# A change to a kernel

A Trainium2 kernel in raw Bass. Each change is traced through the code before it is run; then its result is given, and at the end why.

## The inputs

From the reference program:

~~~python
D_MODEL = 1024
BATCH = 1
SEQ = 512
DEPTH = 2
CTX_LEN = 256
GRID_W = 64
D_MIX = D_MODEL
D_CONV = D_MIX // 2
CONV_WIDTH = 31
H_MLSTM = 4
D_MLSTM = D_MIX - D_CONV
HD_MLSTM = D_MLSTM // H_MLSTM
MLSTM_CHUNK = 64
N_GATES = 4
EVEN_IN = 2 * D_CONV + 4 * D_MLSTM + N_GATES * H_MLSTM
D_POOL = D_MIX // 4
POOL_WINDOWS = (2, 4, 8, 16)
POOL_GROUP = D_POOL // len(POOL_WINDOWS)
HEAD_DIM = 128
N_Q_HEADS = (D_MIX - D_POOL) // HEAD_DIM
N_KV_HEADS = 2
Q_PER_KV = N_Q_HEADS // N_KV_HEADS
D_Q = N_Q_HEADS * HEAD_DIM
D_KV = N_KV_HEADS * HEAD_DIM
ODD_IN = D_POOL + D_Q + 2 * D_KV
Q_BLOCK = 128
ROPE_THETA = 10000.0
D_FF = 256 * ((8 * D_MODEL // 3 + 255) // 256)
FFN_CONV_WIDTH = 3
N_EVEN = (DEPTH + 1) // 2
N_ODD = DEPTH // 2
EPS = 1e-6
ADA_STD = 0.5
kernel_name = 'hybrid_conv_mlstm_pool_gqa_dit_block'
~~~

The reference program's inputs, by name, type and shape:

~~~text
x: float32 [1, 512, 1024]
c: float32 [1, 1024]
ctx: float32 [1, 256, 1024]
c_ctx: float32 [1024]
ada_w: float32 [2, 1024, 6144]
ada_b: float32 [2, 6144]
mix_pre_g: float32 [2, 1024]
mix_post_g: float32 [2, 1024]
ffn_pre_g: float32 [2, 1024]
ffn_post_g: float32 [2, 1024]
ffn_w_in: float32 [2, 1024, 5632]
ffn_conv_w: float32 [2, 3, 2816]
ffn_w_out: float32 [2, 2816, 1024]
even_w_in: float32 [1, 1024, 3088]
even_w_out: float32 [1, 1024, 1024]
conv_dw_w: float32 [1, 31, 512]
conv_ln_g: float32 [1, 512]
conv_ln_b: float32 [1, 512]
mlstm_gate_b: float32 [1, 4, 4]
mlstm_norm_g: float32 [1, 512]
odd_w_in: float32 [1, 1024, 1536]
odd_w_out: float32 [1, 1024, 1024]
pool_w: float32 [1, 4, 64, 64]
pool_scale: float32 [1, 256]
q_norm_g: float32 [1, 128]
k_norm_g: float32 [1, 128]
~~~

## The kernel

This version passes the check below. Parts that the changes do not touch are left out, as marked.

~~~python
from collections import namedtuple
from contextlib import ExitStack
import numpy as np
import concourse.bass as bass
from concourse import mybir
F32 = mybir.dt.float32
F32R = mybir.dt.float32r
ALU = mybir.AluOpType
ACT = mybir.ActivationFunctionType
AX = mybir.AxisListType
P = 128
D = 1024
KD = D // P
LAT = 512
CTX = 256
T = LAT + CTX
NT = T // P
NL = LAT // P
# ... lines 19 to 27 left out
N_Q, N_KV = 6, 2
WINDOWS = (2, 4, 8, 16)
FFN_GROUPS = (8, 8, 6)
SEGS = {T: ((0, LAT), (LAT, T)), LAT: ((0, LAT),)}
# ... lines 32 to 41 left out
class Steps:
    def __init__(self, eng, sem):
        self.eng, self.sem, self.count, self.reg, self.per, self.first = eng, sem, 0, None, 0, 0
# ... lines 45 to 52 left out
    def loop(self, reg, per):
        self.reg, self.per, self.first = reg, per, self.count
    def end(self, trips):
        assert self.count - self.first == self.per, (self.count - self.first, self.per)
        self.count = self.first + self.per * trips
# ... lines 58 to 60 left out
def plan():
    order = [("cond", 1, 0), ("vec", 1, 0), ("xt", 1, 0), ("ada", 1, 0), ("conv", 4, 2), ("gate", 1, 2), ("qkov", 7, 2),
             ("turned", 2, 0), ("o", 1, 2), ("mlstm", 2, 0), ("out0", 1, KD)]
    for l in range(2):
        if l:
            order += [("in1", 4, 2), ("kin", 1, 2), ("vin", 1, 2), ("att", 2, 0), ("out1", 1, KD)]
        for g, size in enumerate(FFN_GROUPS):
# ... lines 68 to 97 left out
SEGMENTS = (((0, 0, 1, None), (0, 1, 3, FIRST), (1, 0, 1, SECOND), (1, 1, 3, THIRD), (2, 0, 1, FOURTH), (2, 1, 2, None)),
            ((0, 0, 1, None), (0, 1, FFN_GROUPS[0] // 2 - 1, None))
            + tuple((g, 0, size // 2, None) for g, size in enumerate(FFN_GROUPS) if g))
# ... lines 101 to 104 left out
def mlstm_steps():
    steps, e = [], 0
    for s in ORDER:
# ... lines 108 to 111 left out
        steps.append([(e + n, x) for n, x in enumerate(of_tile)])
# ... lines 113 to 119 left out
ITEMS = [("S", 0, q) for q in range(6)]
ITEMS += [("X", h - 1, 0) if q == "X" else ("S", h, q) for h in range(1, HEADS) for q in (0, 1, 2, 3, 4, 5, "X")]
PAIRS = {"out0": (2, 0, 1, 3), "out1": (1, 2, 0, 3)}
def build(nc, a, out):
    U, G, N_GRANULES = plan()
    TOK = token_stages()
    ctx = ExitStack()
    with ctx:
        used = {}
        def sem(name):
            if name not in used:
                used[name] = ctx.enter_context(nc.semaphore(name))
            return used[name]
# ... lines 133 to 135 left out
        def place(name, shape, dt=F32, offset=None):
            size = int(np.prod(shape[1:])) * (2 if dt == mybir.dt.bfloat16 else 4)
            if offset is None:
                offset = at[0]
                at[0] += (size + 31) // 32 * 32
                assert at[0] <= top, (name, at[0] - top)
            assert offset + size <= top, name
            return nc.alloc_sbuf_tensor_at(name, shape, dt, offset=offset)
# ... lines 144 to 171 left out
        A0 = at[0]
# ... lines 173 to 203 left out
        hid = place("hid", [P, 8, T], offset=A0 + 24576)
        xn = [place(f"xn{b}", [P, D], offset=SCR + 4096 * b) for b in range(2)]
        tb = [place(f"tb{b}", [P, KD, P], offset=A0 + 18432 + 24576 * b) for b in range(2)]
        junk = place("junk", [P, 512], offset=A0 + 22528)
        junk_x = place("junk_x", [P, D], mybir.dt.bfloat16, offset=A0 + 47104)
        junk_0 = place("junk_0", [P, D], offset=H0)
        gates = [place("gates00", [P, 2, D], offset=A0), place("gates01", [P, 2, D], offset=ADA),
                 place("gates10", [P, 1, D], offset=ADA + 1024), place("gates11", [P, 1, D], offset=ADA + 5120)]
        ada_0 = place("ada_0", [P, 6, KD, 2 * P], offset=A0)
        ada_p1 = place("ada_p1", [P, 2, 2, 256], offset=W_EDGE)
        h_32 = [place(f"h_32{k}", [P, T], offset=H0 + (KD + k) * T * 4) for k in range(KD)]
        xT = place("xT", [P, KD, T], offset=A0 + 49152)
        vrows = place("vrows", [P, 6, P], offset=W_LO + 3 * 4096)
        ada_c = place("ada_c", [P, 4, 512], offset=A0 + 36864)
        ada_acc = place("ada_acc", [P, 512], offset=SCR + 6176)
        ada_d = place("ada_d", [P, 512], offset=SCR + 8224)
        ada_r = place("ada_r", [P, 512], offset=SCR + 8192)
        sums_last = [place("sums_last0", [P, 512], offset=(U0 + 3 * U_LEN * 4 + 31) // 32 * 32),
                     place("sums_last1", [P, 512], offset=W_EDGE + 1024 + (U_LEN * 4 + 31) // 32 * 32)]
        sums_even = [[ada_c[:, 2 * q + e, :] for e in range(2)] for q in range(2)]
        ada_e = place("ada_e", [P, 2, 512], offset=W_EDGE)
        sums_of = [ada_acc[:, :], ada_d[:, :]]
        sums_beside = {"out0": [[ada_s[:, e, x_, :] for x_ in range(2)] for e in range(2)], "down00": [sums_of, [ada_e[:, x_, :] for x_ in range(2)]]}
        inb = place("inb", [P, 8, LAT], offset=A0)
# ... lines 228 to 234 stand in the diff
        rotw = place("rotw", [P, P], offset=A0 + 32768)
        icnt = place("icnt", [P, 2, LAT], offset=A0 + 34304)
        poolw = place("poolw", [P, 2, P], offset=A0 + 38400)
        PW = LAT + 16
        pu = place("pu", [P, 2, PW], offset=A0 + 39424)
        ps2 = place("ps2", [P, 2, PW], offset=A0 + 43648)
        ps4 = place("ps4", [P, 2, PW], offset=A0 + 47872)
        asq = place("asq", [P, 2, T], offset=A0 + 52096)
        adiag = place("adiag", [P, 2, T], offset=A0 + 58240)
        swapped = place("swapped", [P, 2, 2, LAT], offset=A0 + 74624)
        rot_gain = small[:, 8:10]
        rt1 = place("rt1", [P, 2, LAT], offset=A0 + 64384)
        ptile = place("ptile", [P, 2, T], offset=A0 + 68480)
        pT = place("pT", [P, 2, T], offset=A0 + 74624)
        acol = place("acol", [P, 36], offset=ADA)
        arow = place("arow", [P, 24, 4], offset=ADA + 256)
        acc = ctx.enter_context(nc.psum_tensor("acc", [P, 2, 2, 2 * 512], F32))
        m_dram = nc.dram_tensor("m_rows", (2, HEADS, T), F32, kind="Internal").ap()
        g_dram = nc.dram_tensor("g_rows", (6, D), F32, kind="Internal").ap()
        ada0_in = [sem(f"ada0_in{q}") for q in range(8)]
        ada0_sums, ada0_rows, ada0_cols = sem("ada0_sums"), sem("ada0_rows"), sem("ada0_cols")
        x_in = [sem(f"x_in{j}") for j in range(NT)]
        ada1_sums, ada1_cols, mods0 = sem("ada1_sums"), sem("ada1_cols"), sem("mods0")
        raw_full = [sem("raw_full0"), sem("raw_full1")]
# ... lines 259 to 271 left out
        def psum_free(eng, u, i=0):
            eng.wait_ge(set_free[u % 2], u // 2 + 1 + i)
# ... lines 274 to 344 left out
        def load_vectors(eng, first, end):
            for q in range(first, end):
# ... lines 347 to 356 left out
        def load_token(sp, name, w, first, k):
# ... lines 358 to 360 left out
            sp.dma_start(raw[:, n % 2].rearrange("p (k a) c -> p k (a c)", k=2),
                         w[:, first + 2 * pair_of(name, g):first + 2 * pair_of(name, g) + 2, 512 * a:512 * a + 512]
# ... lines 363 to 369 left out
        def _(sp):
            sp.dma_start(ident[:, :], a["identity"]).then_inc(sem("ident_in"), 16)
            for s, name in enumerate(("c", "c_ctx")):
# ... lines 373 to 378 left out
            def load_ada_0(first, end):
                for pos in range(first, end):
# ... lines 381 to 398 left out
            for part in range(2):
                n = G["gate"] + part
                sp.wait_ge(low, n + 3)
                for q, (dst, src) in enumerate(((0, 4), (4, 12), (32, 0), (36, 8))):
# ... lines 403 to 434 left out
            def load_beside(name, w, first, order):
                seq, l, cols = BESIDE[name]
                for what, k in order:
                    if what == "k":
                        load_token(sp, name, w, first, k)
# ... lines 440 to 450 left out
            for l in range(2):
                if l:
# ... lines 453 to 466 left out
                    load_unit(sp, G["vin"], w, 1280)
# ... lines 468 to 480 left out
                for g, off, count, chunks in SEGMENTS[l]:
                    first, name, w = firsts[g], f"down{l}{g}", w_ffn_out[l]
                    if chunks:
# ... lines 484 to 492 left out
                        for j, c in enumerate(chunks):
                            load_ada(sp, c.seq, 1, c.per_cols * i + c.cols, i, c.per_seq)
                            if last:
                                for k in (2 * j, 2 * j + 1):
                                    load_token(sp, name, w, first, k)
                            else:
                                load_up(g, off + count, j)
                    elif ahead:
# ... lines 501 to 518 left out
                    if name in BESIDE:
                        load_beside(name, w, first, (("c", 0), ("k", 4), ("k", 5), ("c", 1), ("k", 6), ("k", 7)))
                    else:
                        for k in range(begun, FFN_GROUPS[g]):
                            load_token(sp, name, w, first, k)
# ... lines 524 to 561 left out
        def product(pe, u, n, rhs, ready, segs=SEGS[T], i=0, ada=None, of=None, halves=(0, 1), amid=None, apart=True):
            s = u % 2
            psum_free(pe, u, i)
            passes = [(seg,) for seg in reversed(segs)] if apart else [segs]
            for e, spans in enumerate(passes):
                for part in range(2):
# ... lines 568 to 570 left out
                    for kk in range(4):
# ... lines 572 to 574 left out
                        for m in halves:
                            c = slice(m * P, (m + 1) * P)
                            for q, (w, x_) in enumerate(((w_hi, rhs[0]), (w_hi, rhs[1]), (w_lo, rhs[0]))):
# ... lines 578 to 585 left out
        def first_products(pe, u, n, rhs, segs, ready, between):
            for e, (t0, t1) in enumerate(segs):
                for x in range(2):
                    s = (u + x) % 2
                    if not e:
                        psum_free(pe, u + x)
                    for part in range(2):
# ... lines 593 to 597 left out
                        for kk in range(4):
                            k = 4 * part + kk
                            for m in range(2):
                                c = slice(m * P, (m + 1) * P)
                                for q, (w, x_) in enumerate(((0, rhs[0]), (0, rhs[1]), (1, rhs[0]))):
# ... lines 603 to 616 left out
        def token_step(pe, name, lhs, a, g, j):
            half, m_ = TOK[name].half, G[name] + a * TOK[name].half + g
            for kk in range(2):
                k = 2 * pair_of(name, g) + kk
                for q, (w, x_) in enumerate(((w_hi, lhs[0]), (w_lo, lhs[0]), (w_hi, lhs[1]))):
# ... lines 622 to 627 left out
        def last_tile(pe, name, lhs, j):
            half = TOK[name].half
            for c in range(2):
                if c:
                    pe.wait_ge(tile_free, TOK[name].tiles + 3)
                for g in range(half):
                    m_ = G[name] + half + g
                    for kk in range(2):
                        k = 2 * pair_of(name, g) + kk
                        for q, (w, x_) in enumerate(((w_hi, lhs[0]), (w_lo, lhs[0]), (w_hi, lhs[1]))):
# ... lines 638 to 641 left out
        def token_products(pe, name, lhs, ready, freed=None, amid=None, begun=False):
            t, d, n = TOK[name], U[name], G[name]
            nt, half = t.nt, t.half
            if not freed and not begun:
                psum_free(pe, d)
            for a in range(2):
                if a and t.edge:
                    for j in range(nt):
# ... lines 650 to 652 left out
                        elif j >= 2:
# ... lines 654 to 696 left out
        def _(pe):
            def always(k):
                pass
            def transpose(dst, src, rows_=P):
                return nc.tensor.transpose(dst, src, ident[0:rows_, 0:rows_])
# ... lines 702 to 708 left out
            psum_free(pe, U["cond"])
# ... lines 710 to 712 left out
            psum_free(pe, u)
            psum_free(pe, U["vec"])
            def turn_vectors():
                pe.wait_ge(sem("vec_in"), 16 * N_VECTORS)
                for b, (n, col) in enumerate(((92, 0), (84, 92), (66, 176), (66, 242), (124, 308))):
# ... lines 718 to 739 left out
            def ada_1_cols():
                pe.wait_ge(ada1_sums, 1)
                psum_free(pe, v)
# ... lines 743 to 779 left out
            psum_free(pe, u)
            pe.wait_ge(sem("rows_ready"), 1)
            for x_, row in enumerate((5, 0, 3, 4)):
# ... lines 783 to 786 left out
            for j in range(NT):
                if j == 3:
                    u += 1
                    psum_free(pe, u)
# ... lines 791 to 793 left out
            def conv_mean():
                psum_free(pe, U["mlstm"])
                pe.wait_ge(sem("conv_done"), 1)
                for t in range(4):
                    for (t0, t1), c in zip(SEGS[T], (HALF, U_CTX)):
# ... lines 799 to 823 left out
            for z, (kind, hd, q) in enumerate(ITEMS):
# ... lines 825 to 827 left out
                if z >= 2:
                    was, of, q_ = ITEMS[z - 2]
                    if was == "S":
                        pe.wait_ge(sem("p_ready"), 16 * of + STEPS[q_][-1][0] + 1)
                    else:
                        pe.wait_ge(sem("merged_ready"), of + 1)
                elif not z:
# ... lines 835 to 837 left out
                if kind == "S":
                    for t0, t1 in (SEGS[T] if ORDER[q] >= NL else SEGS[LAT]):
# ... lines 840 to 853 left out
                if not z:
                    pe.wait_ge(sem("ln_sq_summed"), 1)
                    for t0, t1 in SEGS[T]:
                        last = nc.tensor.matmul(acc[:, 1, 1, t0:t1], ones[:, :], ln_sq[0][:, t0:t1], start=True, stop=True)
                    last.then_inc(sem("ln_var"), 1)
                    psum_free(pe, U["mlstm"] + 1)
# ... lines 860 to 873 left out
            def ffn(l, edge, tokens):
                segs, nt = SEGS[tokens], tokens // P
# ... lines 876 to 906 left out
            def keys_turned(m):
                pe.wait_ge(sem("asq_ready"), N_Q + m + 1)
                for j in range(NT):
                    to = bank(own, m, 1)[:, j * P:(j + 1) * P] if j < 4 else bank(other, 1, 1)[:, (2 * m + j - 4) * P:(2 * m + j - 3) * P]
                    last = transpose(to, asq[:, m, j * P:(j + 1) * P])
                last.then_inc(sem("asq_used"), 1)
            def heads_01():
                q = TOK["down02"].chain + NT
                pe.wait_ge(t_ready, KD + q)
                pe.wait_ge(t_other, q)
                pe.wait_ge(sem("rotw_in"), 16)
                nc.tensor.matmul(bank(own, 0, 1)[:, 0:2], rotw[:, :], vec1[:, 82:84], start=True, stop=True)
                squares_turned(0, other)
            def heads_23():
                pe.wait_ge(sem("gain_taken"), 1)
                squares_turned(1, own)
            def heads_45():
                psum_free(pe, U["vin"])
                pe.wait_ge(sem("sums_taken"), 1)
                squares_turned(2, other)
            product(pe, U["in1"] + 2, G["in1"] + 4, h, always, segs=SEGS[LAT], amid=heads_01)
            product(pe, U["in1"] + 3, G["in1"] + 6, h, always, segs=SEGS[LAT], amid=heads_23)
            tile_wait("down02", 2)
            pe.wait_ge(sem("sums_taken"), 2)
            product(pe, U["kin"], G["kin"], h, always, amid=heads_45)
            def scores(n):
# ... lines 933 to 946 stand in the diff
            pe.wait_ge(low, n + 6)
            pe.wait_ge(sem("sums_taken"), 3)
            for j in range(NT):
                c = slice((j % 4) * 256, (j % 4) * 256 + 256)
                for k in range(KD):
                    slot = (n + k // 4) % 4
                    for q, (w, x) in enumerate(((w_hi, h_hi), (w_hi, h_lo), (w_lo, h_hi))):
                        last = nc.tensor.matmul(acc[:, u % 2, j // 4, c], x[:, k, j * P:(j + 1) * P], w[:, slot, k % 4, :],
                                                start=(k == 0 and q == 0), stop=(k == KD - 1 and q == 2))
                if j == 3:
                    last.then_inc(sem("v_tiles"), 1)
                if j == NT - 1:
                    last.then_inc(unit_done, 1)
                if j == 0:
                    psum_free(pe, U["att"])
                    pe.wait_ge(sem("pooled"), 1)
                    for m in range(2):
                        last = nc.tensor.matmul(bank(own, m, 0), poolw[:, m, :], pu[:, m, 8:8 + LAT], start=True, stop=True)
                    last.then_inc(sem("pool_full"), 1)
                    keys_turned(0)
                if j == 1:
# ... lines 968 to 984 stand in the diff
                if hd >= 2 and i == 0:
                    pe.wait_ge(h_ready, HEADS + hd - 1)
                c = (hd % 2) * 512 + i * P
                for j in range(NT):
                    last = nc.tensor.matmul(acc[:, 1, 1, c:c + P], v1[:, j, (hd // 3) * HD:(hd // 3 + 1) * HD],
                                            pT[:, n % 2, j * P:(j + 1) * P], start=(j == 0), stop=(j == NT - 1))
# ... lines 991 to 1005 stand in the diff
                    for j in (n % 2, n % 2 + 2):
# ... lines 1007 to 1013 stand in the diff
            token_products(pe, "out1", h, lambda k: pe.wait_ge(h_ready, HEADS + k - 1) if k >= 2 else pe.wait_ge(sem("pool_low"), 1),
                           begun=True)
            ffn(1, "out1", LAT)
        @block.scalar
        def _(act):
            sa = Steps(act, sem("act_step"))
            mods_flat = mods[:, :, :, :, :].rearrange("p l c k s -> p l (c k) s")
            def take_high(n, i=0):
                if n >= N_GRANULES:
                    return
                act.wait_ge(raw_full[n % 2], loaded(n, i))
                dst = w_of(n)[0]
                nc.scalar.activation(dst, raw[:, n % 2], ACT.Copy).then_inc(high, 1)
            def unit_high(n, i=0):
                take_high(n, i)
                take_high(n + 1, i)
            def take_ada(l, u, c, i=0):
                bias = (vec0, vec1)[l]
                nv = len(c.vectors)
                for q in range(4):
                    t = 4 * c.cols + q + 4 * c.per_cols * i
                    at_ = 1008 + nv * q
                    dst = mods_flat[:, l, bass.ds(t, 1), :] if nv == 2 else mods_flat[:, l, bass.ds(t, 1), c.vectors[0]]
                    src = acc[:, u % 2, 0, at_:at_ + nv]
# ... lines 1038 to 1073 left out
            def token_part(name, a):
                t, n = TOK[name], G[name]
                for g in range(t.half):
                    granule_used(act, name, a * t.half + g)
                    take_high(n + a * t.half + g + 4)
            def edge(name, l, comp):
# ... lines 1080 to 1082 left out
                for g in range(name == "out0", half - 1):
                    granule_used(act, name, g)
                    take_high(n + g + 4)
# ... lines 1086 to 1088 left out
                take_high(n + half + 3)
                if on:
                    take_high(n + half + 4)
                nc.scalar.activation(mark[:, 5:6], eps[:, 0:1], ACT.Sqrt)
                act.wait_ge(y_eps, EDGES.index(name) + 1)
                for j in range(nt):
                    if j == nt - 1 and name == "down02":
                        for g in range(1, half):
                            granule_used(act, name, half + g)
                            take_high(n + half + g + 4)
                    q = t.chain + j
                    if not on and j == nt - 1:
                        for c, to in enumerate((ysq[:, j, 1:2], xsq[:, NT - 1:NT])):
                            act.wait_ge(sem("quarter_summed"), c + 1)
                            k = slice(512 + 256 * c, 768 + 256 * c)
# ... lines 1104 to 1114 left out
                    if j == nt - 1 and name != "down02":
                        for g in range(1, half - 1):
                            granule_used(act, name, half + g)
                            take_high(n + half + g + 4)
# ... lines 1119 to 1122 left out
                        take_high(n + 2 * half + 3)
# ... lines 1124 to 1165 left out
            def first_high(p):
                act.wait_ge(mods0, p + 1)
                for k in (2 * p, 2 * p + 1):
                    for s_, (t0, t1) in enumerate(SEGS[T]):
# ... lines 1170 to 1184 left out
            take_high(0)
            ada_0_rows(3)
            take_high(1)
# ... lines 1188 to 1190 left out
            unit_high(2)
            act.wait_ge(sem("conv_zero"), 1)
            for i in range(2):
# ... lines 1194 to 1199 left out
                unit_high(n + 4)
# ... lines 1201 to 1204 left out
                for (t0, t1), c in zip(SEGS[T], (U_LAT, U_CTX)):
# ... lines 1206 to 1208 left out
                unit_high(n + 4)
# ... lines 1210 to 1215 left out
            unit_high(G["gate"] + 4)
# ... lines 1217 to 1222 left out
            for j in range(7):
# ... lines 1224 to 1231 left out
                if j < 6:
                    unit_high(G["qkov"] + 2 * j + 4)
# ... lines 1234 to 1245 left out
            unit_high(G["qkov"] + 2 * 6 + 4)
            def load_table(f, c):
                nc.scalar.activation(mark[:, c:c + 1], eps[:, 0:1], f)
            def exps(hd, q, first, end):
                if q == 0 and not first:
                    act.wait_ge(sem(f"m_in{hd % 2}"), 16 * (hd // 2 + 1))
                for e, (d, t0, t1) in STEPS[q][first:end]:
# ... lines 1253 to 1261 left out
            conv_segs = tuple(zip(SEGS[T], (HALF, U_CTX)))
# ... lines 1263 to 1272 left out
            def conv_root():
                load_table(ACT.Sqrt, 13)
                act.wait_ge(sem("ln_var"), 1)
                for t0, t1 in SEGS[T]:
# ... lines 1277 to 1279 left out
            def conv_silu(first):
                for t in (first, first + 1):
# ... lines 1282 to 1291 left out
            def head_squares(hd, first=0, end=NT):
                act.wait_ge(sem("h_summed"), hd + 1)
                for j in range(first, end):
# ... lines 1295 to 1305 left out
            for kind, hd, q in ITEMS:
                if kind == "S":
# ... lines 1308 to 1313 left out
                    if (hd, q) == (0, 1):
                        unit_high(G["o"] + 4)
# ... lines 1316 to 1337 left out
            take_high(G["out0"] + 4)
            head_out(HEADS - 1)
            def ffn(l, tokens):
                segs = SEGS[tokens]
                first_pair = FT // 2 * l
                act.wait_ge(sem("pads_zero"), l + 1)
                for g, off, count, chunks in SEGMENTS[l]:
                    with turns(act, count) as i:
                        u, n, pair = U[f"up{l}{g}"] + 2 * off, G[f"up{l}{g}"] + 4 * off, first_pair + sum(FFN_GROUPS[:g]) // 2 + off
                        if n in early:
                            take_high(n + 4)
# ... lines 1349 to 1353 left out
                        if n not in early:
                            take_high(n + 4, i)
                        take_high(n + 5, i)
# ... lines 1357 to 1363 left out
                        unit_high(n + 4, i)
# ... lines 1365 to 1374 left out
            def query_high(v):
                act.wait_ge(sem("rotated"), 2 * v + 2)
                nc.scalar.activation(q_hi[v][:, :, :], inb[:, 2 + 2 * v:4 + 2 * v, :], ACT.Copy).then_inc(sem("q_high"), 1)
            def square_heads(first_tile, end_tile):
                for m in range(first_tile, end_tile):
                    if m >= 2:
                        act.wait_ge(sem("asq_used"), m - 1)
                    src, tokens = (inb[:, 2 + m, :], LAT) if m < N_Q else (kT[:, m - N_Q, :], T)
                    nc.scalar.activation(asq[:, m % 2, 0:tokens], src, ACT.Square).then_inc(sem("asq_ready"), 1)
            for j in range(4):
                u, n = U["in1"] + j, G["in1"] + 2 * j
                psum_full(act, u)
                for m in range(2):
                    last = nc.scalar.activation(inb[:, 2 * j + m, :], bank(u % 2, m, 0), ACT.Copy)
                last.then_inc(set_free[u % 2], 1)
                if j:
                    psum_read(act, u)
                    square_heads(2 * j - 2, 2 * j)
                    unit_high(n + 4)
# ... lines 1394 to 1396 left out
                else:
                    take_high(n + 4)
                    tile_half("down02", NL, 1, 0)
                    take_high(n + 5)
# ... lines 1401 to 1404 left out
            psum_full(act, u)
            nc.scalar.activation(kT[:, :, :], acc[:, u % 2, :, 0:T], ACT.Copy).then_inc(set_free[u % 2], 1)
            psum_read(act, u)
            square_heads(N_Q, N_Q + N_KV)
            unit_high(G["kin"] + 4)
            act.wait_ge(recip, 1)
            nc.scalar.activation(acol[:, :], acol[:, :], ACT.Sqrt).then_inc(root, 1)
            u = U["vin"]
            act.wait_ge(sem("v_tiles"), 1)
            nc.scalar.activation(v1[:, 0:4, :], acc[:, u % 2, 0, :].rearrange("p (j c) -> p j c", c=256), ACT.Copy
                                 ).then_inc(sem("v_taken"), 1)
            nc.scalar.activation(mark[:, 6:7], eps[:, 0:1], ACT.Exp)
            act.wait_ge(sem("pool_taken"), 1)
            def pool_high():
                nc.scalar.activation(h_hi[:, 0:2, 0:LAT], ps2[:, :, 0:LAT], ACT.Copy).then_inc(sem("pool_high"), 1)
            def head_high(hd):
                if hd < N_Q - 1:
                    act.wait_ge(sem("pv_done"), NL * (hd + 1))
                else:
                    psum_full(act, U["att"] + 1)
                c = (hd % 2) * 512
                nc.scalar.activation(h_hi[:, 2 + hd, 0:LAT], acc[:, 1, 1, c:c + 512], ACT.Copy).then_inc(sem("o_high"), 1)
            def turned_copy(n):
                act.wait_ge(sem("pT_full"), n + 1)
# ... lines 1429 to 1439 stand in the diff
                                     scale=acol[:, n:n + 1], accum_out=arow[:, n, 2:3]).then_inc(sem("score_exp"), 1)
                if n == 0:
# ... lines 1442 to 1454 stand in the diff
            head_high(N_Q - 1)
            edge("out1", 1, 3)
            ffn(1, LAT)
        @block.vector
        def _(dve):
            sd = Steps(dve, sem("dve_step"))
            mods_flat = mods[:, :, :, :, :].rearrange("p l c k s -> p l (c k) s")
            def vt(out_, in0, in1, op):
                return nc.vector.tensor_tensor(out_, in0, in1, op)
            def ada_sums(c, of, i=0, first=0, end=KD):
                seq, nv = c.seq, len(c.vectors)
                def used(k):
                    return 4 * seq + 5 + k // 2 + 4 * c.per_seq * i
                for k in range(first, end):
                    if k % 2 == 0:
                        dve.wait_ge(ada_full[k // 2], 16 * (seq + 1) + 16 * c.per_seq * i)
                    for e, x_ in enumerate(c.vectors):
                        w, scale = ada_w[:, k // 2, k % 2, :], cond[:, k, x_:x_ + 1]
                        if not k:
                            ins = nc.vector.tensor_scalar(of[e], w, scale, None, ALU.mult)
                        else:
                            if k % 2 == 0:
                                dve.wait_ge(ada_used, used(k - 1))
                            else:
# ... lines 1479 to 1484 left out
            def take_low(n, i=0):
                if n < N_GRANULES:
                    dve.wait_ge(high, n + 1 + 4 * i)
                    hi, lo = w_of(n)
                    vt(lo, raw[:, n % 2], hi.bitcast(F32), ALU.subtract).then_inc(low, 1)
            def unit_low(n, i=0):
                take_low(n, i)
                take_low(n + 1, i)
# ... lines 1493 to 1516 left out
            def tile_low(name, j):
                dve.wait_ge(t_high, KD + TOK[name].chain + j + 1)
                c = slice(j * P, (j + 1) * P)
                vt(h_lo[:, :, c], tb[j % 2][:, :, :], h_hi[:, :, c].bitcast(F32), ALU.subtract).then_inc(h_tile, 1)
            def summed(name, g, a, j):
# ... lines 1522 to 1529 left out
                elif g:
# ... lines 1531 to 1537 left out
            def beside_taken(name):
# ... lines 1539 to 1541 left out
                k = slice(4 * cols, 4 * cols + 8)
# ... lines 1543 to 1549 left out
            def first_half(name, g):
                t, n = TOK[name], G[name]
                for m in range(t.half - 1):
                    if name in BESIDE and m % 2 == 0:
                        ada_sums(Chunk((0, 1), BESIDE[name][0] + m // 2, 0, 0, 0), sums_beside[name][m // 2])
                    take_low(n + m + 4)
                if name in BESIDE:
                    beside_taken(name)
            def token_part(name, g, a):
                t, n = TOK[name], G[name]
                if a:
                    for m in range(t.half - 1):
                        take_low(n + t.half + m + 4)
# ... lines 1563 to 1566 left out
                take_low(n + a * t.half + t.half + 3)
            def edge(name, l, comp, rows_in):
# ... lines 1569 to 1583 left out
                for j in range(nt):
                    summed(name, 2, 0, j)
                    if name == "out0" and j == 1:
                        take_low(n + half + 3)
# ... lines 1588 to 1590 left out
                if name != "out0":
                    take_low(n + half + 3)
                if on:
                    take_low(n + half + 4)
# ... lines 1595 to 1616 left out
                def last_added(j):
                    q = t.chain + j
                    dve.wait_ge(x_new, q)
                    for c in range(2):
                        k = slice(512 + 256 * c, 768 + 256 * c)
# ... lines 1622 to 1639 left out
                for j in range(nt):
                    if j == nt - 1 and name == "down02":
                        for m in range(1, half - 1):
                            take_low(n + half + m + 4)
# ... lines 1644 to 1650 left out
                    if mixer and j == nt - 1:
                        added(j)
                        take_low(n + half + 5)
                        normed(j)
                        take_low(n + half + 6)
                        tile_half(name, j - 1, l, comp)
                        take_low(n + 2 * half + 3)
# ... lines 1658 to 1682 left out
                take_low(n + 2 * half + 3)
# ... lines 1684 to 1689 left out
                for j in range(NL, nt):
                    tile_half(name, j, l, comp)
                    take_low(n + 2 * half + j)
# ... lines 1693 to 1714 left out
            def first_mods(p):
                u = U["ada"]
                k = slice(2 * p, 2 * p + 2)
                if p == 3:
                    psum_full(dve, u)
                elif p == 1:
# ... lines 1721 to 1736 left out
                for kk in (2 * p, 2 * p + 1):
                    for s, (t0, t1) in enumerate(SEGS[T]):
# ... lines 1739 to 1741 left out
            def first_low(p):
                for k in (2 * p, 2 * p + 1):
                    dve.wait_ge(t_ready, k + 1)
                    dve.wait_ge(t_high, k + 1)
                    vt(h_lo[:, k, :], h_32[k][:, :], h_hi[:, k, :].bitcast(F32), ALU.subtract).then_inc(h0_ready, 1)
# ... lines 1747 to 1757 left out
            take_low(0)
# ... lines 1759 to 1761 left out
            take_low(1)
# ... lines 1763 to 1765 left out
            unit_low(2)
            taps_len = LAT + HALF + CTX
            def gate_inputs(first):
                for t in (first, first + 1):
                    for (t0, t1), c in zip(SEGS[T], (U_LAT, U_CTX)):
                        last = vt(conv_u[:, t + 1, c:c + t1 - t0], conv_u[:, t + 1, c:c + t1 - t0], sig_b[:, t, t0:t1], ALU.mult)
                last.then_inc(sem("sig_used"), 1)
            def conv_pair(t, lows):
                dve.wait_ge(sem("sig_used"), t // 2 + 1)
                sd.wait()
                for w in range(TAPS):
                    if w in lows:
                        unit_low(lows[w])
                    if (t, w) in ((2, 8), (2, 16)):
                        ada_sums(EVEN[2], sums_even[0], first=0 if w == 8 else 4, end=4 if w == 8 else KD)
# ... lines 1781 to 1790 left out
            unit_low(4)
# ... lines 1792 to 1798 left out
            lat, con = slice(0, LAT), slice(LAT, T)
            dve.wait_ge(sem("gate_log"), 1)
            sd.done(nc.vector.scalar_tensor_tensor(r8[0], r8[0], 0.0, r8[1], ALU.min, ALU.subtract))
# ... lines 1802 to 1811 left out
            sd.done(nc.vector.scalar_tensor_tensor(r8[5], r8[2], b_i, r8[3], ALU.add, ALU.subtract))
            sd.done(nc.vector.scalar_tensor_tensor(r8[0], r8[2], b_i, r8[4], ALU.add, ALU.subtract))
# ... lines 1814 to 1820 left out
            unit_low(16)
# ... lines 1822 to 1824 left out
            conv_segs = tuple(zip(SEGS[T], (HALF, U_CTX)))
# ... lines 1826 to 1839 left out
            unit_low(26)
# ... lines 1841 to 1850 left out
            def conv_low(t):
                dve.wait_ge(sem("conv_high"), t + 1)
                for (t0, t1), c in conv_segs:
                    last = vt(h_lo[:, t, t0:t1], conv_t[t][:, c:c + t1 - t0], h_hi[:, t, t0:t1].bitcast(F32), ALU.subtract)
                last.then_inc(sem("conv_low"), 1)
            def head_low(hd):
                dve.wait_ge(sem("mix_high"), hd + 1)
                vt(h_lo[:, 4 + hd, :], merged[hd][:, :], h_hi[:, 4 + hd, :].bitcast(F32), ALU.subtract).then_inc(h_ready, 1)
# ... lines 1859 to 1861 left out
            def weighted(z, hd, q, first, end):
                nonlocal masked
                for e, (d, t0, t1) in STEPS[q][first:end]:
# ... lines 1865 to 1921 left out
            for z, (kind, hd, q) in enumerate(ITEMS):
# ... lines 1923 to 1931 left out
                if (hd, q) == (0, 1):
                    unit_low(28)
# ... lines 1934 to 1943 left out
                if hd == HEADS - 1 and q in (1, 3):
                    ada_sums(beside[0], sums_e[0], first=q // 2, end=q // 2 + 1)
# ... lines 1946 to 1954 left out
            ada_sums(beside[0], sums_e[0], first=2, end=4)
            head_normed(last)
            ada_sums(beside[0], sums_e[0], first=4, end=6)
            conv_low(2)
            conv_low(3)
            take_low(G["out0"] + 4)
            ada_sums(beside[0], sums_e[0], first=6)
            psum_full(dve, U["mlstm"] + 1)
            for m in range(2):
                c = slice(m * T // 2, (m + 1) * T // 2)
# ... lines 1965 to 1969 left out
            take_low(G["out0"] + 5)
            nc.vector.tensor_copy(mark[:, 3:4], ident[:, 0:1]).then_inc(set_free[0], 1)
            nc.vector.tensor_copy(mark[:, 4:5], ident[:, 0:1]).then_inc(set_free[1], 1)
            ada_sums(beside[1], sums_e[1], first=2)
            take_low(G["out0"] + 6)
# ... lines 1975 to 1981 left out
            def ffn(l, tokens):
                segs = tuple(zip(SEGS[tokens], (G_LAT, G_CTX)))
# ... lines 1984 to 1986 left out
                for g, off, count, chunks in SEGMENTS[l]:
                    tile, pair = sum(FFN_GROUPS[:g]) + 2 * off, FT // 2 * l + sum(FFN_GROUPS[:g]) // 2 + off
                    with turns(dve, count) as i:
# ... lines 1990 to 1995 left out
                        if n in early:
                            take_low(n + 4)
# ... lines 1998 to 2020 left out
                        if n not in early:
                            take_low(n + 4, i)
                        take_low(n + 5, i)
# ... lines 2024 to 2034 left out
                        vt(hid_lo[:, k, 0:tokens], hid_, hid_hi[:, k, 0:tokens].bitcast(F32), ALU.subtract
                           ).then_inc(sem("hid_ready"), 1)
                        unit_low(n + 4, i)
# ... lines 2038 to 2056 left out
            sd.done(nc.vector.tensor_copy(pu[:, :, 8:8 + LAT], inb[:, 0:2, :]))
# ... lines 2058 to 2061 left out
            unit_low(n + 6)
            c8 = slice(8, 8 + LAT)
# ... lines 2064 to 2066 left out
            def head_means(pair, s_):
# ... lines 2068 to 2073 left out
                means(slice(8 * pair, 8 * pair + 8))
            def key_means():
                dve.wait_ge(sem("asq_used"), 8)
                cols = acol[:, NL * N_Q:36].rearrange("p (m j) -> p m j", m=2)
# ... lines 2078 to 2080 left out
                means(slice(NL * N_Q, 36))
            def rotary(v, m):
                if not m:
                    dve.wait_ge(sem(f"swapped_in{v}"), 32)
                    dve.wait_ge(sem("asq_ready"), 2 * v + 2)
                    if v:
                        dve.wait_ge(sem("rotated"), 2 * v)
                x_ = inb[:, 2 + 2 * v + m, :] if v < 3 else kT[:, m, 0:LAT]
# ... lines 2089 to 2099 left out
                vt(x_, x_, rt1[:, m, :], ALU.add).then_inc(sem("rotated"), 1)
            def query_low(v):
                dve.wait_ge(sem("q_high"), v + 1)
                vt(q_lo[:, 2 * v:2 * v + 2, :], inb[:, 2 + 2 * v:4 + 2 * v, :], q_hi[v][:, :, :].bitcast(F32), ALU.subtract
                   ).then_inc(sem("q_split"), 1)
            dve.wait_ge(sem("tab_in"), 16 * 6)
            dve.wait_ge(sem("asq_used"), 2)
            nc.vector.tensor_copy(rot_gain, bank(own, 0, 1)[:, 0:2]).then_inc(sem("gain_taken"), 1)
            head_means(0, other)
            dve.wait_ge(sem("gain_taken"), 1)
            sd.wait()
            rotary(0, 0)
            rotary(0, 1)
            unit_low(n + 8)
            sd.wait()
            sd.done(vt(ps2[0:64, 0, c8], ps2[0:64, 0, c8], icnt[0:64, 0, :], ALU.mult))
            sd.done(vt(ps2[64:128, 0, c8], ps4[64:128, 0, c8], icnt[64:128, 0, :], ALU.mult))
            sd.done(vt(ps2[:, 1, 4:PW - 3], ps4[:, 1, 2:PW - 5], ps4[:, 1, 6:PW - 1], ALU.add))
            head_means(1, own)
            rotary(1, 0)
            rotary(1, 1)
            unit_low(n + 10)
            sd.wait()
            sd.done(vt(ps4[:, 1, c8], ps2[:, 1, 4:4 + LAT], ps2[:, 1, 12:12 + LAT], ALU.add))
            sd.wait()
            sd.done(vt(ps4[64:128, 1, c8], ps4[64:128, 1, c8], icnt[64:128, 1, :], ALU.mult))
            sd.done(vt(ps4[0:64, 1, c8], ps2[0:64, 1, c8], icnt[0:64, 1, :], ALU.mult))
# ... lines 2127 to 2132 stand in the diff
            rotary(2, 0)
            rotary(2, 1)
            dve.wait_ge(sem("pool_full"), 1)
            for m in range(2):
                last = nc.vector.tensor_scalar(ps2[:, m, 0:LAT], bank(own, m, 0), vec1[:, 80 + m:81 + m], None, ALU.mult)
            last.then_inc(sem("pool_taken"), 1)
            rotary(3, 0)
            rotary(3, 1)
            sd.done(nc.vector.tensor_scalar(kT[:, :, LAT:T], kT[:, :, LAT:T], vec1[:, 83:84], None, ALU.mult))
            key_means()
            dve.wait_ge(sem("sums_done"), 4)
            nc.vector.reciprocal(acol[:, :], acol[:, :]).then_inc(recip, 1)
            dve.wait_ge(root, 1)
            for m in range(2):
                c = NL * N_Q + NT * m
                vt(adiag[:, m, :].rearrange("p (j t) -> p j t", t=P), ident[:, :].unsqueeze(1).to_broadcast([P, NT, P]),
                   acol[:, c:c + NT].unsqueeze(2).to_broadcast([P, NT, P]), ALU.mult).then_inc(
# ... lines 2150 to 2163 stand in the diff
                vt(h_lo[:, 2 + hd, 0:LAT], acc[:, 1, 1, c:c + 512], h_hi[:, 2 + hd, 0:LAT].bitcast(F32), ALU.subtract
                   ).then_inc(h_ready, 1)
            def score_bias(n):
                dve.wait_ge(sem("score_full"), n + 1)
                sd.done(nc.vector.reduce_max(arow[:, n, 0:1], acc[:, 0, n % 2, 0:T], AX.X))
                sd.wait()
                nc.vector.tensor_scalar(arow[:, n, 1:2], arow[:, n, 0:1], acol[:, n:n + 1], -1.0, ALU.mult, ALU.mult
# ... lines 2171 to 2184 stand in the diff
            dve.wait_ge(sem("pool_high"), 1)
            vt(h_lo[:, 0:2, 0:LAT], ps2[:, :, 0:LAT], h_hi[:, 0:2, 0:LAT].bitcast(F32), ALU.subtract).then_inc(sem("pool_low"), 1)
            unit_low(G["vin"] + 4)
            head_low(N_Q - 1)
            dve.wait_ge(h_ready, HEADS + N_Q)
            nc.vector.tensor_copy(mark[:, 7:8], ident[:, 0:1]).then_inc(set_free[0], 1)
            nc.vector.tensor_copy(mark[:, 8:9], ident[:, 0:1]).then_inc(set_free[1], 1)
            edge("out1", 1, 3, 80)
            ffn(1, LAT)
            edge("down12", 1, 0, 96)
        @block.gpsimd
        def _(pool):
            nc.gpsimd.memset(mark[:, 9:10], 0.0).then_inc(low, 4)
            nc.gpsimd.memset(mark[:, 10:11], 0.0).then_inc(ada_used, 4)
            pool.wait_ge(h0_ready, KD)
            for first, end in ((0, U_LAT), (U_LAT + LAT, U_CTX), (U_CTX + CTX, U_LEN)):
                ins = nc.gpsimd.memset(conv_u[:, :, first:end], 0.0)
            ins.then_inc(sem("conv_zero"), 1)
            pool.wait_ge(unit_done, U["turned"] + 1)
            pool.wait_ge(sem("m_out"), 32)
            nc.gpsimd.memset(v_tok[:, :, :, HD:VW], 1.0).then_inc(sem("v_ones"), 1)
            for kind, hd, q in ITEMS:
                if kind == "S":
                    s_tile = ORDER[q]
# ... lines 2209 to 2216 left out
            for v in range(4):
# ... lines 2218 to 2220 left out
                x_ = inb[:, 2 + 2 * v:4 + 2 * v, :] if v < 3 else kT[:, :, 0:LAT]
# ... lines 2222 to 2226 left out
def constants():
# ... lines 2228 to 2239 left out
    for g, w in enumerate(WINDOWS):
# ... lines 2241 to 2256 left out
~~~

## The check

Each version is built for the chip and then run in the instruction-level simulator with its race detector on. The run must end, and the outputs must be finite and agree with the reference within bounds. A version can fail by a data race, a semaphore race, a deadlock, NaN or inf, wrong values, a read of memory that it has not written, or a refusal by the build. The simulator fills memory that was never written with NaN and refuses most reads of bytes that still belong to an earlier tile. The race detector takes semaphore waits and drains, with what follows from them, as order. Queue order serves between TensorE's matmuls and transposes, except in the row-tile case below; on another engine it does not order a compute instruction's write after an earlier compute instruction's read, whatever the distance. It also counts as data races, when nothing orders them, two engines on one PSUM bank and 32-partition quadrant, reads included; two matmuls from different row tiles of one tiling mode into one bank and quadrant; and two Pool instructions in which different Q7 cores both read or both write the same 16 partitions, the cores being counted from each operand's start partition. A wait on an engine's compute instruction covers its earlier compute instructions. Most reads of SBUF or PSUM bytes last written under another tensor's name are refused, padding included.

## Change 1, to the kernel above

~~~diff
--- before.py
+++ after.py
@@ -228,7 +228,8 @@
         q_hi = [place(f"q_hi{v}", [P, 2, LAT], F32R, offset=(A0, W_EDGE, W_EDGE + 4096)[v]) for v in range(3)]
         q_lo = place("q_lo", [P, N_Q, LAT], F32R, offset=A0 + 4096)
         k_hi = place("k_hi", [P, N_KV, T], F32R, offset=ADA + 9216)
-        k_lo = place("k_lo", [P, N_KV, T], F32R, offset=A0 + 16384)
+        q_first = place("q_first", [P, P], offset=A0 + 33280)
+        k_lo = [place(f"k_lo{kv}", [P, T], F32R, offset=A0 + (28672, 19456)[kv]) for kv in range(N_KV)]
         kT = place("kT", [P, N_KV, T], offset=A0 + 16384)
         v1 = place("v1", [P, NT, N_KV * HD], offset=A0 + 22528)
         rope = place("rope", [P, 2, LAT], offset=A0 + 28672)
@@ -933,14 +934,22 @@
                 hd, i = divmod(n, NL)
                 if n >= 2:
                     pe.wait_ge(sem("score_exp"), n - 1)
-                if not i and hd % 2 == 0:
+                c, kv = slice(i * P, (i + 1) * P), hd // 3
+                if not n:
+                    pe.wait_ge(sem("k_scaled"), 1)
+                    pe.wait_ge(sem("first_query"), 1)
+                    for t0, t1 in SEGS[T]:
+                        last = nc.tensor.matmul(acc[:, 0, 0, t0:t1], q_first[:, :], kT[:, 0, t0:t1], start=True, stop=True)
+                    last.then_inc(sem("score_full"), 1)
+                    return
+                if i == (n == 1) and hd % 2 == 0:
                     pe.wait_ge(sem("q_split"), hd // 2 + 1)
-                if not i and hd % 3 == 0:
+                if i == (n == 1) and hd % 3 == 0:
                     pe.wait_ge(sem("k_split"), hd // 3 + 1)
-                c, kv = slice(i * P, (i + 1) * P), hd // 3
                 for t0, t1 in SEGS[T]:
-                    for x, (q_, k_) in enumerate(((q_hi[hd // 2][:, hd % 2, c], k_hi), (q_lo[:, hd, c], k_hi), (q_hi[hd // 2][:, hd % 2, c], k_lo))):
-                        last = nc.tensor.matmul(acc[:, 0, n % 2, t0:t1], q_, k_[:, kv, t0:t1], start=(x == 0), stop=(x == 2))
+                    for x, (q_, k_) in enumerate(((q_hi[hd // 2][:, hd % 2, c], k_hi), (q_lo[:, hd, c], k_hi), (q_hi[hd // 2][:, hd % 2, c], None))):
+                        k_part = k_[:, kv, t0:t1] if k_ else k_lo[kv][:, t0:t1]
+                        last = nc.tensor.matmul(acc[:, 0, n % 2, t0:t1], q_, k_part, start=(x == 0), stop=(x == 2))
                 last.then_inc(sem("score_full"), 1)
             u, n = U["vin"], G["vin"]
             psum_free(pe, u)
@@ -968,17 +977,22 @@
                     keys_turned(1)
                 if j == 3:
                     pe.wait_ge(sem("pool_taken"), 1)
-                    pe.wait_ge(sem("kdiag_ready"), 2)
                     for m in range(2):
+                        pe.wait_ge(sem("kdiag_ready"), m + 1)
                         for t0, t1 in SEGS[T]:
                             last = nc.tensor.matmul(acc[:, own, m, t0:t1], ones[:, :], adiag[:, m, t0:t1], start=True, stop=True)
-                    last.then_inc(sem("kb_full"), 1)
+                        last.then_inc(sem("kb_full"), 1)
                 if j == 4:
                     pe.wait_ge(sem("v_taken"), 1)
                     scores(0)
             u = U["att"]
-            psum_free(pe, u + 1)
-            scores(1)
+            def turned_probs(n):
+                pe.wait_ge(sem("pn_ready"), n + 1)
+                if n >= 1:
+                    pe.wait_ge(sem("pT_ready"), n)
+                for j in range(NT):
+                    last = transpose(acc[:, 1, 0, j * P:(j + 1) * P], ptile[:, n % 2, j * P:(j + 1) * P])
+                last.then_inc(sem("pT_full"), 1)
             def weighted_values(n):
                 hd, i = divmod(n, NL)
                 pe.wait_ge(sem("pT_ready"), n + 1)
@@ -991,15 +1005,15 @@
                 if n < N_Q * NL - 1:
                     last.then_inc(sem("pv_done"), 1)
                 return last
-            for n in range(N_Q * NL):
+            turned_probs(0)
+            psum_free(pe, u + 1)
+            scores(1)
+            scores(2)
+            weighted_values(0)
+            for n in range(1, N_Q * NL):
                 if n + 2 < N_Q * NL:
                     scores(n + 2)
-                pe.wait_ge(sem("pn_ready"), n + 1)
-                if n >= 1:
-                    pe.wait_ge(sem("pT_ready"), n)
-                for j in range(NT):
-                    last = transpose(acc[:, 1, 0, j * P:(j + 1) * P], ptile[:, n % 2, j * P:(j + 1) * P])
-                last.then_inc(sem("pT_full"), 1)
+                turned_probs(n)
                 if n + 2 >= N_Q * NL:
                     pe.wait_ge(low, G["out1"] + 5)
                     pe.wait_ge(h_ready, HEADS + 2)
@@ -1007,7 +1021,7 @@
                         last = token_step(pe, "out1", h, 0, 0, j)
                     if n == N_Q * NL - 1:
                         last.then_inc(part_used, 1)
-                if n >= 1:
+                if n >= 2:
                     weighted_values(n - 1)
             last = weighted_values(N_Q * NL - 1)
             last.then_inc(unit_done, 2)
@@ -1429,11 +1443,14 @@
                 if n >= 2:
                     act.wait_ge(sem("pv_done"), n - 1)
                 nc.scalar.activation(pT[:, n % 2, :], acc[:, 1, 0, 0:T], ACT.Copy).then_inc(sem("pT_ready"), 1)
-            for kv in range(N_KV):
+            def key_high(kv):
                 act.wait_ge(sem("k_scaled"), kv + 1)
                 nc.scalar.activation(k_hi[:, kv, :], kT[:, kv, :], ACT.Copy).then_inc(sem("k_high"), 1)
+            key_high(0)
             for n in range(N_Q * NL):
-                if n >= 2:
+                if n == 1:
+                    turned_copy(0)
+                if n >= 3:
                     turned_copy(n - 2)
                 act.wait_ge(sem("score_max"), n + 1)
                 nc.scalar.activation(ptile[:, n % 2, :], acc[:, 0, n % 2, 0:T], ACT.Exp, bias=arow[:, n, 1:2],
@@ -1442,13 +1459,15 @@
                     psum_full(act, u)
                     nc.scalar.activation(v1[:, 4:6, :], acc[:, u % 2, 1, 0:512].rearrange("p (j c) -> p j c", c=256), ACT.Copy
                                          ).then_inc(set_free[u % 2], 1)
-                elif n == 1:
+                elif n == 5:
+                    key_high(1)
+                elif n in (7, 9):
+                    take_high(G["vin"] + 4 + (n - 7) // 2)
+                elif n == 11:
                     query_high(2)
-                elif n == 2:
-                    unit_high(G["vin"] + 4)
-                elif n == 3:
+                elif n == 13:
                     pool_high()
-                elif n % NL == 2:
+                elif n % NL == 2 and n > 2:
                     head_high(n // NL - 1)
             turned_copy(N_Q * NL - 2)
             turned_copy(N_Q * NL - 1)
@@ -2127,6 +2146,9 @@
             sd.wait()
             vt(pu[:, 0, c8], ps2[:, 0, c8], pu[:, 0, c8], ALU.subtract)
             vt(pu[:, 1, c8], ps4[:, 1, c8], pu[:, 1, c8], ALU.subtract).then_inc(sem("pooled"), 1)
+            dve.wait_ge(sem("rotated"), 2)
+            nc.vector.tensor_copy(q_first[:, :], inb[:, 2, 0:P]).then_inc(sem("first_query"), 1)
+            dve.wait_ge(sem("first_query"), 1)
             query_low(0)
             query_low(1)
             head_means(2, other)
@@ -2150,14 +2172,15 @@
                        sem("kdiag_ready"), 1)
             sd.done(nc.vector.tensor_scalar(acol[:, 0:NL * N_Q], acol[:, 0:NL * N_Q], scale, None, ALU.mult))
             sd.wait()
-            dve.wait_ge(sem("kb_full"), 1)
             dve.wait_ge(sem("rotated"), 8)
             for kv in range(N_KV):
+                dve.wait_ge(sem("kb_full"), kv + 1)
                 vt(kT[:, kv, :], kT[:, kv, :], acc[:, own, kv, 0:T], ALU.mult).then_inc(sem("k_scaled"), 1)
-            for kv in range(N_KV):
+            def key_low(kv):
                 dve.wait_ge(sem("k_high"), kv + 1)
-                vt(k_lo[:, kv, :], kT[:, kv, :], k_hi[:, kv, :].bitcast(F32), ALU.subtract).then_inc(sem("k_split"), 1)
-            unit_low(n + 12)
+                vt(k_lo[kv][:, :], kT[:, kv, :], k_hi[:, kv, :].bitcast(F32), ALU.subtract).then_inc(sem("k_split"), 1)
+            key_low(0)
+            first = n + 12
             def head_low(hd):
                 dve.wait_ge(sem("o_high"), hd + 1)
                 c = (hd % 2) * 512
@@ -2171,14 +2194,20 @@
                                         ).then_inc(sem("score_max"), 1)
             score_bias(0)
             for n in range(N_Q * NL):
-                if n + 1 < N_Q * NL:
+                if 1 <= n < N_Q * NL - 1:
                     score_bias(n + 1)
                 dve.wait_ge(sem("score_exp"), n + 1)
                 sd.done(nc.vector.reciprocal(arow[:, n, 3:4], arow[:, n, 2:3]))
                 sd.wait()
                 nc.vector.tensor_scalar(ptile[:, n % 2, :], ptile[:, n % 2, :], arow[:, n, 3:4], None, ALU.mult
                                         ).then_inc(sem("pn_ready"), 1)
-                if n == 4:
+                if n == 0:
+                    score_bias(1)
+                if n == 6:
+                    key_low(1)
+                if n in (2, 3):
+                    take_low(first + n - 2)
+                if n == 12:
                     query_low(2)
                 if n % NL == 3 and n > NL:
                     head_low(n // NL - 1)
~~~

### Trace

1. Hunks in order.
 - Placement: adds `q_first` (512 B at A0+33280). `k_lo` becomes two tiles, at A0+28672 (rope bytes) and A0+19456 (kT[:, 1] bytes).
 - PE `scores`: n=0 is one fp32 matmul per segment, q_first by kT[:, 0]. The `q_split`/`k_split` waits move to n=1.
 - PE vin loop: `kdiag_ready` is awaited per m, and `kb_full` is incremented per m.
 - PE attention: `turned_probs` is pulled out, and 0 is peeled before scores(1), scores(2) and weighted_values(0).
 - ACT: `key_high` is split. turned_copy(0) sits at n=1, key_high(1) at 5, take_high at 7 and 9, query_high(2) at 11, pool_high at 13.
 - DVE: writes q_first, waits `kb_full` per kv, and runs key_low(0) early and key_low(1) at 6. It runs score_bias(1) after n=0, take_low at 2 and 3, and query_low(2) at 12.

2. Bytes of the new tiles. rotw is A0+32768..33280 and icnt starts at 34304, so q_first at 33280..33792 lies in the gap between them. k_lo0 is 768*4 = 3072 B, 28672..31744, inside rope (28672..32768). k_lo1 is 19456..22528, exactly kT[:, 1], with v1 starting at 22528. hid and tb0 also cover some of these bytes, but they belong to the FFN and to the out0, down02 and out1 edges. Placements in lines 173 to 203 are left out.

3. Does key_low(0) overwrite rope while a rotary still reads it? DVE queue order does not serve here. `dve.wait_ge(sem("rotated"), 8)` stands before the key scaling, and the final add of each of the eight rotary calls increments it. That wait covers the earlier DVE reads. It closes for the printed users; lines 2089 to 2099 and the Pool body are partly left out.

4. q_first. Its source inb[:, 2] is final once rotary(0, 0) ends, and `rotated` >= 2 is awaited. q_lo lies at A0+4096, so query_low(0) overwrites inb[:, 2:4] in place. Could that write pass the copy's read? `dve.wait_ge(sem("first_query"), 1)` sits between them. PE waits `first_query` and `k_scaled` 1 before reading. Both matmul operands are F32 in SBUF, and the outputs are 512 and 256 columns, one bank each, which the Trainium skill's PSUM page allows. The values are the unsplit query and key, so the product is the same to better precision.

5. kb banks. set_free and v1 use vin's set, and the scores use set 0. The v_taken wait before scores(0) puts vin in set 0, so `own` is 1. kb m=0 is in banks 4,5 and m=1 in banks 6,7. DVE may read m=0 while PE writes m=1: different banks, which the skill's PSUM page permits. `kdiag_ready` 1 comes after key_means, so bank 7 with the second key's turned squares has been read, and `pool_taken` frees banks 4 and 6. DVE waits `kb_full` 1, then 2; PE is the only incrementer.

6. Is kb m=1 still being read when weighted_values(0) writes bank 6? scores(0) waited only `k_scaled` 1. turned_probs(0) comes first, though, with `pn_ready` 1. That DVE instruction follows the second `k_scaled` product, and a wait covers earlier ones. turned_probs(0) itself writes banks 4,5, whose reader was `k_scaled` 1. Closed.

7. First trips, for a cycle.
 - PE scores(0): score_full 1. DVE score_bias(0): score_max 1. ACT exp(0): score_exp 1, then the v1 tail and set_free.
 - DVE n=0 skips the early score_bias and gives pn_ready 1. PE turned_probs(0) gives pT_full 1. ACT n=1 runs turned_copy(0), giving pT_ready 1.
 - PE passes psum_free and runs scores(1), needing q_split 1 and k_split 1. key_low(0) comes before score_bias(0) on DVE, and key_high(0) before ACT's loop.
 - DVE score_bias(1) gives score_max 2, and ACT exp(1) gives score_exp 2. PE scores(2) needs score_exp 1; weighted_values(0) needs pT_ready 1.
 - DVE n=1: score_bias(2) needs score_full 3, present; then pn_ready 2. PE n=1: scores(3) needs score_exp 2; turned_probs(1) needs pn_ready 2 and pT_ready 1.
 - ACT n=2 does no copy and needs score_max 3. ACT n=3 runs turned_copy(1) on pT_full 2.
 No circle. score_bias runs for 0, 1, 2..23, once each.

8. Buffer reuse. exp(2) overwrites ptile[0]: ACT has waited pT_full 1 at n=1. exp(3) follows turned_copy(1). turned_copy(2) at ACT n=4 needs pv_done 1, from weighted_values(0). scores(2) rewrites banks 0,1 after score_exp 1, and score_exp follows DVE's reduce_max through score_max. scores(1) enters banks 2,3 after set_free, so ACT's read of v tiles 4,5 is finished. weighted_values(0) reads v1[4:6], ordered by the same psum_free.

9. Condition `i == (n == 1)`. At n=1, i=1 equals True, so q_split 1 and k_split 1 are awaited. For other n it means i=0: n=8 needs q_split 2, n=12 k_split 2, n=16 q_split 3. scores(12) is issued at PE n=10. ACT n=5 raises k_high 2 and DVE n=6 raises k_split 2, needing nothing past item 7. scores(16) is issued at PE n=14; query_high(2) at ACT 11 and query_low(2) at DVE 12 precede it. key_low(1) writes over kT[:, 1] only after k_high 2, so ACT's read is done. Nobody reads kT[:, 1] afterwards.

10. Weight granules. `first` = n+12 = G["in1"]+12 = vin+2, saved before the loop reuses n. take_low(vin+2) and (vin+3) at DVE 2 and 3 need the highs ACT made by `unit_high(G["kin"] + 4)`. ACT's take_high(vin+4) at 7 and (vin+5) at 9 need raw halves released by those lows, four or more trips earlier; (7-7)//2=0 and (9-7)//2=1. PE's `low` wait of G["out1"]+5 at n=22 needs granule vin+2, long done. The vin weights being replaced were read before unit_done, awaited by ACT at n=0. SP's lines there are left out.

11. Middle and last trips. ACT branches 0, 5, 7, 9, 11, 13 do not collide with n%4==2, and `n > 2` prevents head_high(-1). At ACT n=6 head_high(0) needs pv_done 4, from weighted_values(3) at PE n=4, which needs turned_copy(3) at ACT n=5. PE n=23 runs weighted_values(22), then 23; ACT ends with copies 22 and 23. pool_high at 13 still precedes DVE's `pool_high` wait after the loop and the `pool_low` wait in token_products.

12. Nothing found fails. The riskiest new access is k_lo0 over rope, closed by `dve.wait_ge(sem("rotated"), 8)`; next is bank 6 under weighted_values(0), closed by `pn_ready` 1. What remains is in left-out lines, chiefly other users of rope or the gap. The forecast is a pass.

Verdict before the run: it passes the check (chance of passing: 88 in 100).

### Result

The version passed the check. It also gave the right result on a Trainium2 chip.

## Why change 1 passed

A near version read memory that it had not written, or went out of bounds:

~~~text
RuntimeError: Attempt to read data for sbuf tensor inb_126 (id: 83) accessed memory that's potentially conflicting with
  - q_lo_130 (line 143, 
~~~

From that version to this one:

~~~diff
--- before.py
+++ after.py
@@ -229,4 +229,5 @@
         q_lo = place("q_lo", [P, N_Q, LAT], F32R, offset=A0 + 4096)
         k_hi = place("k_hi", [P, N_KV, T], F32R, offset=ADA + 9216)
+        q_first = place("q_first", [P, P], offset=A0 + 33280)
         k_lo = [place(f"k_lo{kv}", [P, T], F32R, offset=A0 + (28672, 19456)[kv]) for kv in range(N_KV)]
         kT = place("kT", [P, N_KV, T], offset=A0 + 16384)
@@ -937,7 +938,7 @@
                 if not n:
                     pe.wait_ge(sem("k_scaled"), 1)
-                    pe.wait_ge(sem("rotated"), 2)
+                    pe.wait_ge(sem("first_query"), 1)
                     for t0, t1 in SEGS[T]:
-                        last = nc.tensor.matmul(acc[:, 0, 0, t0:t1], inb[:, 2, c], kT[:, 0, t0:t1], start=True, stop=True)
+                        last = nc.tensor.matmul(acc[:, 0, 0, t0:t1], q_first[:, :], kT[:, 0, t0:t1], start=True, stop=True)
                     last.then_inc(sem("score_full"), 1)
                     return
@@ -2146,4 +2147,7 @@
             vt(pu[:, 0, c8], ps2[:, 0, c8], pu[:, 0, c8], ALU.subtract)
             vt(pu[:, 1, c8], ps4[:, 1, c8], pu[:, 1, c8], ALU.subtract).then_inc(sem("pooled"), 1)
+            dve.wait_ge(sem("rotated"), 2)
+            nc.vector.tensor_copy(q_first[:, :], inb[:, 2, 0:P]).then_inc(sem("first_query"), 1)
+            dve.wait_ge(sem("first_query"), 1)
             query_low(0)
             query_low(1)
@@ -2202,6 +2206,6 @@
                 if n == 6:
                     key_low(1)
-                if n in (8, 9):
-                    take_low(first + n - 8)
+                if n in (2, 3):
+                    take_low(first + n - 2)
                 if n == 12:
                     query_low(2)
~~~

The weak place is the source of the first score. `inb` rows are 2048 bytes, so row 2 begins at A0+4096, where `q_lo` also begins, and `query_low(0)` writes `q_lo[:, 0:2]` over `inb[:, 2:4]`.

In the near version `scores(0)` read `inb[:, 2, c]` after `k_scaled` 1 and `rotated` 2. The `k_scaled` increment is a DVE instruction issued after `query_low(0)`, and by the check's rule a wait on it covers the engine's earlier ones. So the read always came after the overwrite. Its message names this pair: a read of `inb_126` conflicting with `q_lo_130`. The deciding rule, from the check, is that most reads of bytes last written under another tensor's name are refused. The diff also moves `take_low` from trips 8 and 9 to 2 and 3. Those trips come after `scores(0)`, so that move plays no part in this message.

Here `nc.vector.tensor_copy(q_first[:, :], inb[:, 2, 0:P])` saves the rotated query while those bytes are still `inb`'s. Its `rotated` 2 wait covers `rotary(0, 0)` and `rotary(0, 1)`. The following `dve.wait_ge(sem("first_query"), 1)` orders `query_low(0)`'s write after the copy's read, which DVE queue order would not do. PE waits on the same semaphore and reads `q_first`. Its 512 bytes at A0+33280 end at 33792, between `rotw`, which ends at 33280, and `icnt` at 34304.

The trace in hindsight. The forecast was right. Step 4 decided it: it found that `query_low(0)` overwrites `inb[:, 2:4]` and closed the overwrite with the `first_query` wait. The near version fails on those very bytes. Step 12 ranked `k_lo0` over `rope` and bank 6 above `q_first`, though the one fault shown by a run lay at `q_first`.

Steps 2, 3 and 10 leaned on left-out lines: other placements, the inside of `rotary` and of the Pool loop, and the loads on SP. Step 5 inferred vin's set from the `v_taken` wait. The pass settles these doubts for the simulator, and the chip run gave the right result.

To carry over. When a read moves from a split copy back to the original tensor, check whether the split was written in place over it and whether the read's waits put it after that write. If so, place the split elsewhere, as `k_lo0` is here, or give an earlier copy its own bytes and a wait or an explicit drain before the overwrite.
